# A change to a kernel

A Trainium2 kernel in Tile. Each change is traced through the code before it is run; then its result is given, and at the end why.

## The inputs

From the reference program:

~~~python
D_MODEL = 1024
BATCH = 1
SEQ = 256
DEPTH = 1
EPS = 1e-6
HEAD_DIM = 64
ROPE_THETA = 10000.0
NSA_HEADS = 8
NSA_KV_GROUPS = 2
NSA_GROUP = NSA_HEADS // NSA_KV_GROUPS
NSA_WIDTH = NSA_HEADS * HEAD_DIM
KV_WIDTH = NSA_KV_GROUPS * HEAD_DIM
CMP_BLOCK = 32
CMP_STRIDE = 16
CMP_HIDDEN = 128
SEL_BLOCK = 64
SEL_TOPK = 16
WINDOW = 512
Q_CHUNK = 32
FORCE_BONUS = 1000.0
HGRN_HEADS = 4
HGRN_EXPAND = 128
HGRN_HEAD_V = 128
HGRN_WIDTH = HGRN_HEADS * HGRN_EXPAND
HGRN_V_WIDTH = HGRN_HEADS * HGRN_HEAD_V
HGRN_CHUNK = 32
PEER_HEADS = 8
PEER_NKEYS = 128
PEER_NEXPERTS = PEER_NKEYS * PEER_NKEYS
PEER_QDIM = 256
PEER_TOPK = 16
PEER_TOK_CHUNK = 128
IN_SPLITS = (NSA_WIDTH, KV_WIDTH, KV_WIDTH, KV_WIDTH, KV_WIDTH, KV_WIDTH, KV_WIDTH, 3 * NSA_HEADS, HGRN_WIDTH, HGRN_WIDTH, HGRN_V_WIDTH, HGRN_V_WIDTH, 2 * D_MODEL)
IN_COLS = NSA_WIDTH + 6 * KV_WIDTH + 3 * NSA_HEADS + 2 * HGRN_WIDTH + 2 * HGRN_V_WIDTH + 2 * D_MODEL
kernel_name = 'nsa_hgrn2_peer_hybrid_block'
~~~

The reference program's inputs, by name, type and shape:

~~~text
x: float32 [1, 256, 1024]
c: float32 [1, 1024]
w_ada: float32 [1, 1024, 6144]
b_ada: float32 [1, 6144]
g_mix: float32 [1, 1024]
g_ffn: float32 [1, 1024]
w_in: float32 [1, 1024, 5400]
cmp_pos_k: float32 [1, 32, 64]
cmp_pos_v: float32 [1, 32, 64]
w_ck1: float32 [1, 2048, 128]
w_ck2: float32 [1, 128, 64]
w_cv1: float32 [1, 2048, 128]
w_cv2: float32 [1, 128, 64]
hgrn_lb_logits: float32 [2, 512]
hgrn_out_norm: float32 [1, 128]
w_branch: float32 [1, 2, 512, 1024]
w_out: float32 [1, 1024, 1024]
w_peer_q: float32 [1, 1024, 2048]
peer_sub_keys: float32 [1, 2, 8, 128, 128]
peer_u: float32 [1, 16384, 1024]
peer_v: float32 [1, 16384, 1024]
g_final: float32 [1024]
~~~

## The kernel

This version passes the check below. Parts that the changes do not touch are left out, as marked.

~~~python
from contextlib import ExitStack, nullcontext
from itertools import chain
import numpy as np
import concourse.bass as bass
import concourse.tile as tile
from concourse import mybir
from concourse._compat import with_exitstack
from concourse.masks import make_identity
F32 = mybir.dt.float32
F32R = mybir.dt.float32r
BF = mybir.dt.bfloat16
F16 = mybir.dt.float16
U32 = mybir.dt.uint32
AF = mybir.ActivationFunctionType
OP = mybir.AluOpType
AX = mybir.AxisListType
P = 128
D = 1024
T = 256
ND = D // P
NT = T // P
# ... lines 22 to 27 stand in the diff
NG = 2
# ... lines 29 to 37 stand in the diff
_o = 0
for _n, _w in (("c", 8), ("b", 48), ("gm", 8), ("gf", 8), ("ng", 1), ("lb", 8), ("pk", 16), ("pv", 16),
               ("ck2", 64), ("cv2", 64)):
    _SMALL[_n] = (_o, _w)
    _o += _w
NSMALL = _o
_CONST = {}
_o = 0
for _n, _w in (("cos", 128), ("sin", 128)):
# ... lines 47 to 50 left out
def ap_of(t, offset, dims):
    return bass.AP(tensor=t.tensor, offset=t.offset + offset, ap=[list(t.ap[0])] + dims)
@with_exitstack
def hybrid_block(ctx: ExitStack, tc: tile.TileContext, A):
    nc = tc.nc
    base = ctx.enter_context(tc.tile_pool(name="base", bufs=1))
    stream = ctx.enter_context(tc.tile_pool(name="stream", bufs=4))
    psum = ctx.enter_context(tc.tile_pool(name="psum", bufs=2, space=bass.MemoryType.PSUM))
    pre = ExitStack()
    pp = pre.enter_context(tc.tile_pool(name="pre", bufs=1))
    def ahead_of(name):
        return tc.high_priority(AHEAD[name]) if name in AHEAD else nullcontext()
    def load(src):
        r = stream.tile([P, WMAX], F32, name="raw", bufs=4)
        r = r[:, :src.shape[-1]]
        nc.sync.dma_start(r, src)
        return r
    def split_into(hi, lo, src, hook=None):
        nc.scalar.copy(hi, src)
        trail = lambda: nc.vector.tensor_tensor(lo, src, hi.bitcast(F32), op=OP.subtract)
        (hook or (lambda t: t()))(trail)
    def split_raw(r, into=None, hook=None):
        n = r.shape[-1]
        if into is not None:
            split_into(into[0], into[1], r, hook)
            return into
        hi = stream.tile([P, WMAX], F32R, name="hi", tag="hl", bufs=HL)[:, :n]
        lo = stream.tile([P, WMAX], F32R, name="lo", tag="hl", bufs=HL)[:, :n]
        split_into(hi, lo, r, hook)
        return hi, lo
    def split(src):
        with ahead_of("split"):
            return split_raw(load(src))
    def mm(out, l, r, start, stop):
        nc.tensor.matmul(out, l, r, start=start, stop=stop, skip_group_check=True)
    def mm3(out, lh, ll, rh, rl, start, stop):
        mm(out, lh, rh, start, False)
        mm(out, lh, rl, False, False)
        mm(out, ll, rh, False, stop)
    def pa(name):
        return psum.tile([P, 512], F32, name=name, tag="a", bufs=2)
    def ps(name):
        return psum.tile([P, 512], F32, name=name, tag="s", bufs=2)
    def py(name):
        return psum.tile([P, 512], F32, name=name, tag="y", bufs=4)
    small = base.tile([P, NSMALL], F32, name="small")
    nc.sync.dma_start(small, A["small"])
    S = {n: small[:, o:o + w] for n, (o, w) in _SMALL.items()}
    xT = base.tile([P, ND, T], F32, name="xT")
    for b in range(2):
        nc.sync.dma_start(xT[:, 4 * b:4 * b + 4], A["x"][:, 4 * b:4 * b + 4])
    const = pp.tile([P, NCONST], F32, name="const")
    C = {n: const[:, o:o + w] for n, (o, w) in _CONST.items()}
    ident = base.tile([P, P], F32, name="ident")
    make_identity(nc, ident)
    ones = base.tile([P, P], F32, name="ones")
    nc.vector.memset(ones, 1.0)
    warm = base.tile([P, 1], F32, name="warm")
    epsc = base.tile([P, 1], F32, name="epsc")
    nc.vector.memset(epsc, EPS)
    reset = pp.tile([P, T], F32, name="reset")
# ... lines 112 to 128 stand in the diff
            ada_sum(k, j)
            yield
        nc.vector.tensor_tensor(mod[:, k], mod[:, k], S["b"][:, k * ND:(k + 1) * ND], op=OP.add)
        if k == 4:
            nc.vector.scalar_tensor_tensor(modA[:, 1], mod[:, k], 1.0, S["gf"], op0=OP.add, op1=OP.mult)
    def advance(it, n=1):
        for _ in range(n):
            next(it, None)
    def rsqrt_start(r, ms, sums, scale):
        nc.vector.tensor_scalar(ms, sums, scale, EPS, op0=OP.mult, op1=OP.add)
        nc.scalar.activation(r, sums, AF.Abs_reciprocal_sqrt, bias=epsc, scale=scale)
    def rsqrt_step(r, ms, t):
        nc.vector.tensor_tensor(t, r, r, op=OP.mult)
        nc.vector.scalar_tensor_tensor(t, t, -0.5, ms, op0=OP.mult, op1=OP.mult)
        nc.vector.scalar_tensor_tensor(r, t, 1.5, r, op0=OP.add, op1=OP.mult)
    def rsqrt_to(r, ms, t, sums, scale):
        rsqrt_start(r, ms, sums, scale)
        rsqrt_step(r, ms, t)
    def rsqrt(pool, sums, n, scale, name, tag, bufs):
        ms, r, t = (pool.tile([P, n], F32, name=name + k, tag=tag, bufs=bufs) for k in "mrt")
        rsqrt_to(r, ms, t, sums, scale)
        return r
    def preload(func, after=None):
        nc.scalar.activation(warm, ones[:, 0:1] if after is None else after, func)
    ms_ = tc.manual_schedule()
    ms_.__enter__()
    pss = ps("ssq")
    nc.scalar.activation(cs, S["c"], AF.Sigmoid)
    nc.vector.tensor_tensor(cs, cs, S["c"], op=OP.mult)
    pcr = [py("pcr").rearrange("p (j q) -> p j q", j=4) for b in range(2)]
    for dt in range(ND):
        mm(pcr[dt // 4][:, dt % 4], cs[:, dt:dt + 1].to_broadcast([P, P]), ident, True, True)
    lbt = S["lb"].rearrange("p (r h) -> p r h", r=2)
    lb = base.tile([P, 6, 4], F32, name="lbw")
    nc.vector.tensor_tensor(lb[:, 2], lbt[:, 0], lbt[:, 1], op=OP.max)
    nc.vector.tensor_tensor(lb[:, 3], lbt[:, 0], lb[:, 2], op=OP.subtract)
    nc.vector.tensor_tensor(lb[:, 4], lbt[:, 1], lb[:, 2], op=OP.subtract)
    nc.scalar.activation(lb[:, 3:5], lb[:, 3:5], AF.Exp)
    preload(AF.Abs_reciprocal_sqrt)
    for b in range(2):
        nc.scalar.copy(crow[:, 512 * b:512 * b + 512], pcr[b].rearrange("p j q -> p (j q)"))
    xr = pp.tile([P, ND, T], F32, name="xr", tag="y8", bufs=2)
    for b in range(2):
        x4 = xT[:, 4 * b:4 * b + 4]
        nc.vector.tensor_tensor(xr[:, 4 * b:4 * b + 4], x4, x4, op=OP.mult)
        nc.vector.tensor_tensor(xr[:, 4 * b:4 * b + 2], xr[:, 4 * b:4 * b + 2], xr[:, 4 * b + 2:4 * b + 4], op=OP.add)
        for dt in range(4 * b, 4 * b + 2):
            mm(pss[:, :T], ones, xr[:, dt], dt == 0, dt == 5)
    hh = base.tile([P, ND, T], F32R, name="hh", tag="H", bufs=2)
    hl = base.tile([P, ND, T], F32R, name="hlo", tag="H", bufs=2)
    bg = base.tile([P, ND], F32, name="bg")
    nc.vector.scalar_tensor_tensor(bg, S["b"][:, ND:2 * ND], 1.0, S["gm"], op0=OP.add, op1=OP.mult)
    room = [pp.tile([P, 8, 512], F32, name="wf", tag="mg"), pp.tile([P, 4, 512], F32, name="wf2", tag="y8", bufs=2)]
    room += [pp.tile([P, 2, 512], F32, name="wf3", tag="p4", bufs=3) for i in range(3)]
    room = [t[:, i] for t in room for i in range(t.shape[1])]
    of = [(pa if i < 2 else py)("col").rearrange("p (a c) -> p a c", a=2) for i in range(2 * NG)]
    def f_some(j):
        for i in range(4 * NG):
            w = room[NG * j + i // 4][:, i % 4 * P:i % 4 * P + P]
            mm(of[i // 2][:, i % 2], w, xr[:, j], j == 0 and i % 2 == 0, j == ND - 1)
    def remainder(j):
        nc.vector.tensor_tensor(hl[:, j], xr[:, j], hh[:, j].bitcast(F32), op=OP.subtract)
    for j in range(ND):
        col = slice(j, j + 1)
        ada_sum(1, j)
# ... lines 194 to 231 left out
    ada = chain(ada_col(2), ada_col(4), ada_col(3))
    def tform(w, out, rh=None, rl=None):
        wh, wl = w
        rh, rl = (hh, hl) if rh is None else (rh, rl)
        for dt in range(ND):
            c = slice(dt * P, (dt + 1) * P)
            mm(out, wh[:, c], rh[:, dt], dt == 0, False)
            mm(out, wh[:, c], rl[:, dt], False, False)
        for dt in range(ND):
            c = slice(dt * P, (dt + 1) * P)
            mm(out, wl[:, c], rh[:, dt], False, dt == ND - 1)
    def rowform(src, n=256):
# ... lines 244 to 250 left out
        for hf in range(-(-ND // m)):
            rows = range(m * hf, min(m * hf + m, ND))
            wh, wl = split(src[hf][:, :len(rows) * n])
# ... lines 254 to 310 left out
    def queries(i):
# ... lines 312 to 315 left out
        pt = ps("pqT").rearrange("p (j a t) -> p j a t", j=2, a=NT)
# ... lines 317 to 322 left out
    R = {}
    def k_transpose(rot, name):
        kT[name] = pp.tile([P, 2, T], F32, name="kT" + name)
        nc.gpsimd.memset(kT[name], 0.0)
        pt = ps("pk").rearrange("p (a t) -> p a t", a=4)
        for tt in range(NT):
# ... lines 329 to 332 left out
    def cmp_rows(dup, pos, name):
        pt = ps("pc").rearrange("p (g t) -> p g t", g=2)
# ... lines 335 to 337 left out
        r = pp.tile([P, 16, 2, 15], F32, name="R" + name, tag="t2k", bufs=T2K)
# ... lines 339 to 348 left out
        R[name] = (rh, rl)
# ... lines 350 to 355 left out
        for tt in range(NT):
# ... lines 357 to 374 left out
        for tt in range(NT):
# ... lines 376 to 386 left out
    def compress(name):
        ph = ps("ph")
        rh, rl = R[name]
        for hf in range(2):
# ... lines 391 to 403 left out
        pt = ps("pht")
# ... lines 405 to 437 left out
    def softmax_gate(pS, nh, nk, prob, g24, clamp):
        st = pp.tile([P, 4, 8], F32, name="st", bufs=4)
# ... lines 440 to 444 left out
        for h in range(nh):
            nc.scalar.activation(prob[:, h], pS[:, h], AF.Exp, bias=st[:, 1, h:h + 1], scale=0.125,
                                 accum_out=st[:, 2, h:h + 1])
# ... lines 448 to 455 left out
    def attend(tt, bi, br, g):
# ... lines 457 to 459 left out
        if tt not in pos_:
            pos_[tt] = py("po").rearrange("p (j t) -> p j t", j=4)
        po = pos_[tt]
# ... lines 463 to 473 left out
        for kb in range(tt + 1):
            pt = ps("pT").rearrange("p (h t) -> p h t", h=4)
# ... lines 476 to 481 left out
    def attend_cmp(tt):
        assert done.count(tt) == 4
        qs = slice(tt * P, (tt + 1) * P)
        po = pos_[tt]
# ... lines 486 to 492 left out
        pt = ps("pTc").rearrange("p (g t) -> p g t", g=4)
# ... lines 494 to 510 left out
        nc.scalar.activation(f, f, AF.Identity, scale=-1.0, bias=ones[:, 0:1])
# ... lines 512 to 514 left out
        nc.scalar.activation(ki, bcum, AF.Exp, scale=-1.0)
# ... lines 516 to 524 left out
    def within():
        ke, ki = rec["ke"], rec["ki"]
        rec["ker"] = ker = pp.tile([P, NT, 4, P], F32, name="ker", tag="ker")
        for tt in range(NT):
            s = slice(tt * P, (tt + 1) * P)
            pt = ps("pke").rearrange("p (h t) -> p h t", h=4)
# ... lines 531 to 552 left out
    def recur(c):
        tt, cc = c // 4, c % 4
        if cc == 0:
            rec["po"] = py("poh").rearrange("p (h t) -> p h t", h=4)
        po, eb, ker, v = rec["po"], rec["eb"], rec["ker"], hv[0]
        if cc == 0:
            for h in range(4):
                mm(po[:, h], v[:, tt, h * P:(h + 1) * P], AT[tt][:, h], h == 0, False)
        rs = slice(32 * cc, 32 * cc + 32)
        if c > 0:
            for h in range(4):
                mm(po[:, h, rs], state[0][:, h], qd[h // 2][:, h % 2, c * 32:(c + 1) * 32], False, cc == 3 and h == 3)
        if c < 7:
            pkv = py("pkv").rearrange("p (h t) -> p h t", h=4)
# ... lines 567 to 570 left out
            if c == 0:
                nc.scalar.copy(new, pkv)
            else:
                for h in range(4):
                    nc.vector.scalar_tensor_tensor(new[:, h], state[0][:, h], eb[:, h, c * 32 + 31:c * 32 + 32],
                                                   pkv[:, h], op0=OP.mult, op1=OP.add)
            state[0] = new
        if cc == 3:
            oraw[tt] = pp.tile([P, 4, P], F32, name="oraw", tag="t2b", bufs=5)
            nc.scalar.copy(oraw[tt], po)
    def recur_norm(tt):
        s = slice(tt * P, (tt + 1) * P)
        on = oraw[tt]
        sq = pp.tile([P, 512], F32, name="sqh", tag="t2k", bufs=T2K)
        nc.scalar.activation(sq, on.rearrange("p h t -> p (h t)"), AF.Square)
        pq = ps("pq")
        mm(pq, ones, sq, True, True)
# ... lines 588 to 591 left out
        split_into(ohh[:, :, s], ohl[:, :, s], on)
    count = {}
    for ch in ORDER:
        i = count.get(ch, 0)
# ... lines 596 to 603 left out
        elif ch == "a":
            advance(ada)
        elif ch == "M":
# ... lines 607 to 609 left out
        elif ch.isdigit():
# ... lines 611 to 615 left out
                    attend(j // 5, *((2, "w", 0), (2, "w", 1), (1, "s", 0), (1, "s", 1))[j % 5])
        else:
            with ahead_of(ch):
                {"f": forget, "p": lambda: rec_query(i), "g": lambda: rec_gate(i), "q": lambda: queries(0),
                 "Q": lambda: queries(1), "K": keys_cs, "W": keys_w, "V": values_cs, "h": lambda: rec_value(0),
                 "H": lambda: rec_value(1), "x": lambda: compress("k"), "X": lambda: compress("v"),
                 "c": compressed_k, "C": compressed_v, "d": decays, "e": within, "r": lambda: recur(i)}[ch]()
    assert n_merge == 8 and count["r"] == 8 and count["p"] == count["g"] == 2
    preload(AF.Abs_reciprocal_sqrt, mg[:, 15, 0:1])
# ... lines 625 to 650 stand in the diff
        return ready[used[0] - 1]
    with ahead_of("br"):
        prefetch()
        prefetch()
    ctx.enter_context(tc.manual_schedule())
    yh = pp.tile([P, ND, T], F32R, name="yh", tag="y8", bufs=2)
    yl = pp.tile([P, ND, T], F32R, name="yl", tag="y8", bufs=2)
    for cp in range(4):
        pb = []
        for br, (zh, zl) in enumerate(((oah, oal), (ohh, ohl))):
            wh, wl = take()
            o = pa("pbr").rearrange("p (a t) -> p a t", a=2)
            for a in range(2):
                for kt in range(4):
                    c = slice(kt * 256 + a * P, kt * 256 + a * P + P)
                    mm3(o[:, a], wh[:, c], wl[:, c], zh[:, kt], zl[:, kt], kt == 0, kt == 3)
            yb = pp.tile([P, 2, T], F32, name="yb%d" % br, tag="t2k", bufs=T2K)
            pb.append(yb)
            def evac(trail):
                nc.vector.tensor_tensor(yb, o, mg[:, 8 * br + 2 * cp:8 * br + 2 * cp + 2], op=OP.mult)
                if br == 1:
                    nc.vector.tensor_tensor(pb[0], pb[0], pb[1], op=OP.add)
                    nc.scalar.copy(yh[:, 2 * cp:2 * cp + 2], pb[0])
                trail()
            prefetch(evac)
            if 2 * cp + br in ADA_BR:
                advance(ada)
        nc.vector.tensor_tensor(yl[:, 2 * cp:2 * cp + 2], pb[0], yh[:, 2 * cp:2 * cp + 2].bitcast(F32), op=OP.subtract)
    pss = ps("ssq2")
    hx = base.tile([P, ND, T + 2], F32R, name="hx", tag="H", bufs=2)
    hy = base.tile([P, ND, T + 2], F32R, name="hy", tag="H", bufs=2)
    def pair(name, n, zh, zl, before_last=None):
        o = [py(name)[:, :n] for j in range(2)]
        w = [take(), take()]
        for dt in range(ND):
            c = slice(dt * P, (dt + 1) * P)
            for j in range(2):
                mm(o[j], w[j][0][:, c], zh[:, dt], dt == 0, False)
            mm(o[0], w[0][1][:, c], zh[:, dt], False, False)
            for j in range(2):
                mm(o[j], w[j][0][:, c], zl[:, dt], False, j == 0 and dt == ND - 1)
        for dt in range(ND):
            mm(o[1], w[1][1][:, dt * P:(dt + 1) * P], zh[:, dt], False, dt == ND - 1)
        return o
    prefetch()
    sqa = None
    for j in range(ND):
        if j == 0:
            o2 = pair("pout", T, yh, yl)
        if j > 1:
            o = pa("pout")[:, :T]
            tform(take(), o, yh, yl)
# ... lines 703 to 705 left out
        def evac(trail):
            nc.vector.scalar_tensor_tensor(xT[:, j], o, mod[:, 2, j:j + 1], xT[:, j], op0=OP.mult, op1=OP.add)
            nc.scalar.activation(hx[:, j, :T], xT[:, j], AF.Identity, scale=A1)
            trail()
            nc.vector.scalar_tensor_tensor(hy[:, j, :T], xT[:, j], A1, hx[:, j, :T].bitcast(F32), op0=OP.mult,
                                           op1=OP.subtract)
        prefetch(evac)
        sq = pp.tile([P, T], F32, name="sq", tag="t2k", bufs=T2K)
        nc.scalar.activation(sq, xT[:, j], AF.Square)
        if j == 0:
            sqa = sq
        else:
            sqn = pp.tile([P, T], F32, name="sqa", tag="t2k", bufs=T2K)
            nc.vector.tensor_tensor(sqn, sqa, sq, op=OP.add)
            sqa = sqn
        if j == 3:
            advance(ada, 99)
            shc = base.tile([P, ND, 2], F32, name="shc")
            nc.vector.memset(shc, 0.0)
            nc.vector.tensor_copy(shc[:, :, 0], mod[:, 3])
            nc.scalar.copy(hx[:, :, T:], shc)
            nc.vector.tensor_tensor(hy[:, :, T:], shc, hx[:, :, T:].bitcast(F32), op=OP.subtract)
    prefetch()
    o2 = pair("pq16", T + 2, hx, hy)
    mm(pss[:, :T], ones, sqa, True, True)
    prefetch()
    r2t = [base.tile([P, T], F32, name="r2%d" % i) for i in range(1)]
    r2 = r2t[0]
    t2 = [pp.tile([P, T], F32, name="r2" + k, tag="r1k", bufs=3) for k in "mt"]
# ... lines 735 to 751 stand in the diff
    i1T = pe.tile([P, T], F16, name="i1T")
    i2T = pe.tile([P, T], F16, name="i2T")
    gth = pe.tile([P, T], F16, name="gth")
    gtl = pe.tile([P, T], F16, name="gtl")
    iota = pe.tile([P, P, 4], F16, name="iota")
# ... lines 757 to 768 stand in the diff
        for b in range(4):
            o = py("psc").rearrange("p (h k) -> p h k", h=4)
            for h in range(4):
                hp = 4 * b + h
# ... lines 773 to 778 stand in the diff
        for v, m, i in rows:
            nc.vector.max_index(i[:, 0:8], m[:, 0:8], v)
        for v, m, i in rows:
            nc.vector.match_replace(v, m[:, 0:8], v, -3.0e38)
        yield 1.2
        for v, m, i in rows:
            nc.vector.max(m[:, 8:16], v)
        for v, m, i in rows:
            nc.vector.max_index(i[:, 8:16], m[:, 8:16], v)
        yield 0.8
    def topk(tt, sco):
        s = slice(tt * P, (tt + 1) * P)
        vals = sc(256).rearrange("p (h p2 k) -> p h p2 k", h=8, p2=2)
        idx = sc(256).bitcast(U32).rearrange("p (h p2 k) -> p h p2 k", h=8, p2=2)
        for h in range(8):
            yield from top16([(sco[:, 2 * h + i], vals[:, h, i], idx[:, h, i]) for i in range(2)])
        nc.vector.tensor_tensor(comb[:, :, :64].rearrange("p h (i j) -> p h i j", i=4),
                                vals[:, :, 0, 0:4, None].to_broadcast([P, 8, 4, 16]),
                                vals[:, :, 1, None, :].to_broadcast([P, 8, 4, 16]), op=OP.add)
        nc.vector.tensor_tensor(comb[:, :, 64:].rearrange("p h (i j) -> p h i j", i=12),
                                vals[:, :, 0, 4:16, None].to_broadcast([P, 8, 12, 4]),
                                vals[:, :, 1, None, 0:4].to_broadcast([P, 8, 12, 4]), op=OP.add)
        top = sc(128).rearrange("p (h k) -> p h k", h=8)
        pos = sc(128).bitcast(U32).rearrange("p (h k) -> p h k", h=8)
        for h in range(0, 8, 2):
            yield from top16([(comb[:, h + i], top[:, h + i], pos[:, h + i]) for i in range(2)])
# ... lines 805 to 810 left out
        nc.vector.scalar_tensor_tensor(fi, fi, -12.0, f4, op0=OP.add, op1=OP.max)
        nc.vector.tensor_scalar(f4, fi, 16.0, None, op0=OP.mult)
        nc.vector.tensor_scalar(ft, fi, 4.0, 48.0, op0=OP.mult, op1=OP.add)
        nc.vector.tensor_tensor(f4, f4, ft, op=OP.min)
        ij = sc(128).bitcast(F16).rearrange("p (a n) -> p a n", a=2)
        nc.vector.tensor_copy(ij[:, 0], fi)
        nc.vector.tensor_tensor(ij[:, 1], fp, f4, op=OP.subtract)
        yield 1.4
        ix16 = sc(128).bitcast(F16).rearrange("p (h p2 k) -> p h p2 k", h=8, p2=2)
        nc.vector.tensor_copy(ix16, idx)
        sel = sc(256).rearrange("p (a n) -> p a n", a=2)
        for a in range(2):
            nc.vector.tensor_tensor(oh, ij[:, a, :, None].to_broadcast([P, P, 16]),
                                    rank[:, None, :].to_broadcast([P, P, 16]), op=OP.is_equal)
            yield 2.2
            oh4 = oh.rearrange("p (h k) r -> p h k r", h=8)
            nc.vector.tensor_tensor(oh4, oh4, ix16[:, :, a, None, :].to_broadcast([P, 8, 16, 16]), op=OP.mult)
            yield 1.14
            nc.vector.tensor_reduce(sel[:, a], oh, axis=AX.X, op=OP.add)
            yield 2.2
        g = sc(128).rearrange("p (h k) -> p h k", h=8)
        gs = sc(8)
        nc.vector.tensor_tensor(g, top, top[:, :, 0:1].to_broadcast([P, 8, 16]), op=OP.subtract)
        nc.scalar.activation(g, g, AF.Exp)
        yield 0.2
        yield 1.4
        nc.vector.tensor_reduce(gs, g, axis=AX.X, op=OP.add)
        nc.vector.reciprocal(gs, gs)
# ... lines 839 to 844 stand in the diff
        nc.tensor.transpose(pt[:, 1], sel[:, 1], ident)
        nc.tensor.transpose(pt[:, 2], g.rearrange("p h k -> p (h k)"), ident)
        yield 0.0
        nc.scalar.copy(i1T[:, s], pt[:, 0])
        nc.scalar.copy(i2T[:, s], pt[:, 1])
        nc.scalar.copy(gth[:, s], pt[:, 2])
# ... lines 851 to 935 stand in the diff
        while budget[0] > 0:
            c = next(it, None)
# ... lines 938 to 958 stand in the diff
        nc.scalar.copy(bq[:, j:j + 1], o[:, T:T + 1])
        nc.scalar.activation(qp[:, j], qp[:, j], AF.Identity, bias=bq[:, j:j + 1])
    query(0, o2[0], lambda: None)
    before = o2[1]
    for j in range(2, 17):
        o = before
        if j < 16:
            before = py("pq16")[:, :T + 2]
            tform(take(), before, hx, hy)
            prefetch(lambda trail: query(j - 1, o, trail))
        else:
            query(j - 1, o, lambda: None)
        if j == 4:
            nc.sync.dma_start(keys, A["keys"])
        if 3 <= j < 7:
            k = 2 * (j - 3)
            nc.vector.tensor_tensor(h2[:, k:k + 2], xT[:, k:k + 2], r2[:, None, :].to_broadcast([P, 2, T]), op=OP.mult)
# ... lines 976 to 1037 stand in the diff
    ang = np.arange(T, dtype=np.float32)[:, None] * inv[None, :]
    cos = np.cos(ang).astype(np.float32)
    sin = np.sin(ang).astype(np.float32)
    cosf = np.concatenate([cos, cos], 1).reshape(NT, P, 64).transpose(1, 0, 2).reshape(P, 128)
    sinf = np.concatenate([-sin, sin], 1).reshape(NT, P, 64).transpose(1, 0, 2).reshape(P, 128)
    p = np.arange(P)
    mask = np.zeros((P, 256), np.float32)
    mask[:, 128:][p[None, :] > p[:, None]] = NEG
    maskc = np.full((NT, P, 32), NEG, np.float32)
    for tt in range(NT):
# ... lines 1048 to 1050 left out
    maskc = maskc.transpose(1, 0, 2).reshape(P, 64)
    blk = ((p[:, None] // 32 == p[None, :] // 32) & (p[:, None] <= p[None, :])).astype(np.float32)
    return np.concatenate([cosf, sinf], 1).astype(np.float32), np.concatenate([mask, maskc, blk], 1).astype(np.float32)
def _layout(inp):
    a = {k: np.asarray(v) for k, v in inp.items()}
    out = {}
    out["x"] = a["x"][0].T.reshape(ND, P, T).transpose(1, 0, 2)
    col = lambda v: v.reshape(-1, P).T
    pos = lambda v: v.reshape(16, 2, 64).transpose(1, 2, 0).reshape(P, 16)
    w = a["w_in"][0]
    heads = list(HEADS)
    q = w[:, 0:512].reshape(D, 8, 64)[:, heads].reshape(D, 512)
    kc, vc, ks, vs, kw, vw = (w[:, 512 + 128 * i:640 + 128 * i] for i in range(6))
    gl = w[:, 1280:1304].reshape(D, 8, 3).transpose(0, 2, 1).reshape(D, 24)
    hq, hf, hi, hg = (w[:, 1304 + 512 * i:1816 + 512 * i] for i in range(4))
    mg = w[:, 3352:5400]
    out["small"] = np.concatenate([
        col(a["c"][0]), col(a["b_ada"][0]), col(a["g_mix"][0]), col(a["g_ffn"][0]), col(a["hgrn_out_norm"][0]),
# ... lines 1069 to 1076 stand in the diff
    out["w_vg"] = np.concatenate([vg, np.zeros((P, 280), vg.dtype)], 1).reshape(P, 3, 840).transpose(1, 0, 2)
    tcol = lambda m: m.reshape(ND, P, -1, P).transpose(2, 1, 0, 3).reshape(-1, P, 1024)
    out["w_col"] = tcol(np.concatenate([hf, hq, hg, mg], 1))
    out["w_first"] = np.concatenate([hf, hq, hg], 1).reshape(ND, P, 3, 512).transpose(2, 0, 1, 3)
    for n in ("k", "v"):
        out["w_c" + n] = (a["w_c%s1" % n][0].reshape(2, 8, 2, 64, P).transpose(0, 2, 3, 1, 4).reshape(2, P, 1024))
    wb = a["w_branch"][0]
    b0 = wb[0].reshape(8, 64, D)[heads].reshape(512, D)
    out["w_br"] = np.stack([b0, wb[1]]).reshape(2, 4, P, 4, 256).transpose(0, 3, 2, 1, 4).reshape(2, 4, P, 1024)
    out["w_out"] = tcol(a["w_out"][0])
# ... lines 1087 to 1095 stand in the diff
    from concourse.bass_utils import run_bass_kernel_spmd as _run
    nc = _bacc.Bacc("TRN2", target_bir_lowering=False, num_devices=1)
    arrays, args = {}, {}
    for name, a in _layout(inputs).items():
        arrays[f"in_{name}_dram"] = a
        args[name] = nc.dram_tensor(f"in_{name}_dram", a.shape, mybir.dt.from_np(a.dtype), kind="ExternalInput").ap()
    args["out"] = nc.dram_tensor("out_0_dram", (T, D), F32, kind="ExternalOutput").ap()
    with tile.TileContext(nc) as tc:
        hybrid_block(tc, args)
    r = _run(nc, [arrays], core_ids=[0])
    return r.results[0]["out_0_dram"].reshape(1, T, D)
~~~

## The check

Each version is built for the chip and then run in the instruction-level simulator with its race detector on. The run must end, and the outputs must be finite and agree with the reference within bounds. A version can fail by a data race, a semaphore race, a deadlock, NaN or inf, wrong values, a read of memory that it has not written, or a refusal by the build. The simulator fills memory that was never written with NaN and refuses most reads of bytes that still belong to an earlier tile. Tile gives a tile its slot at its first write; tiles of one tag take their slots in the order in which the code first writes them, while other ready work may be reordered; a deadlock over slots is found when the kernel is built.

## Change 1, to the kernel above

~~~diff
--- before.py
+++ after.py
@@ -22,6 +22,9 @@
 EPS = 1e-6
 NEG = -1e30
 GS = 2.0 ** 14
+DT = 192
+NS = T - DT
+NJ = P * NS // P
 WMAX = 1024
 T2K = 6
 HL = 6
@@ -29,9 +32,7 @@
 ORDER = "hafpHgpaadgeaWQaaarVrKaqarrararXrxaCacr2301NM45a8M76aM9aaMMaaMaMaaaMa"
 AHEAD = dict(C=400, K=60, W=10, X=30, br=60, c=200, d=10, f=100, p=10, rn=30, split=30, x=10)
 ADA_BR = [0,1,2,3]
-KA = 34
-BU = 1.4
-BV = 1.2
+BU = 2.3
 TC = 8
 HEADS = (0, 4, 1, 5, 2, 6, 3, 7)
 _SMALL = {}
@@ -112,17 +113,12 @@
     nc.vector.memset(reset, 1.0)
     nc.vector.memset(ap_of(reset, 0, [[32, 8], [1, 1]]), 0.0)
     cs = base.tile([P, ND], F32, name="cs")
-    crow = pp.tile([P, D], F32, name="crow")
+    crow = base.tile([P, D], F32, name="crow")
     mod = base.tile([P, 6, ND], F32, name="mod")
     modA = base.tile([P, 2, ND], F32, name="modA")
-    def ada_step(acc, dt, first):
-        r = load(A["ada"][dt])
-        if first:
-            nc.vector.tensor_scalar(acc, r, cs[:, dt:dt + 1], None, op0=OP.mult)
-        else:
-            nc.vector.scalar_tensor_tensor(acc, r, cs[:, dt:dt + 1], acc, op0=OP.mult, op1=OP.add)
-    def ada_sum(k, j):
-        r = load(A["ada_t"][k, j])
+    def ada_sum(k, j, r=None):
+        if r is None:
+            r = load(A["ada_t"][k, j])
         nc.vector.scalar_tensor_tensor(r, r, 1.0, crow, op0=OP.mult, op1=OP.mult, accum_out=mod[:, k, j:j + 1])
     def ada_col(k):
         for j in range(ND):
@@ -625,26 +621,33 @@
     srcs = [A["w_br"][br, cp] for cp in range(4) for br in range(2)] + [A["w_out"][j] for j in range(ND)]
     srcs += [A["w_pq"][j] for j in range(16)]
     n_pre = len(srcs)
-    srcs += [A["u"][k] for k in range(P)] + [A["v"][k] for k in range(P)]
-    ready, last, ahead = [], [], []
+    ready, ahead = [], []
+    tabs = [A["u"][k] for k in range(P)] + [A["v_row"][k * P:(k + 1) * P] for k in range(P)]
+    held = []
     used = [0]
+    def table_ahead():
+        i = len(held)
+        if i >= len(tabs):
+            return
+        tag = "raw" if i % 5 in (0, 3) or i < 3 else "hl"
+        r = stream.tile([P, WMAX], F32, name="tab", tag=tag, bufs=4 if tag == "raw" else HL)
+        nc.sync.dma_start(r, tabs[i])
+        held.append(r)
     def load_ahead():
         i = len(ready) + len(ahead)
         if i < len(srcs):
             ahead.append(load(srcs[i]))
+        elif len(held) < 3:
+            table_ahead()
     def prefetch(hook=None):
         i = len(ready)
         if i >= len(srcs):
+            if hook is not None:
+                hook(lambda: None)
             return
         while len(ahead) < 1:
             load_ahead()
-        into = None
-        k = i - (len(srcs) - 4)
-        if k >= 0:
-            if k == 0:
-                last.append(pe.tile([P, 8, D], F32R, name="last", tag="ga"))
-            into = [last[0][:, 2 * k + a] for a in range(2)]
-        ready.append(split_raw(ahead.pop(0), into, hook))
+        ready.append(split_raw(ahead.pop(0), None, hook))
         load_ahead()
     def take():
         used[0] += 1
@@ -735,17 +738,14 @@
     rsqrt_to(r2, t2[0], t2[1], pss[:, :T], 1.0 / D)
     pre.close()
     pe = ctx.enter_context(tc.tile_pool(name="peer", bufs=1, reuse_waits="tile"))
-    GB = pe.tile([P, (P - KA) * T], F32, name="gb")
-    ga = pe.tile([P, KA, T], F32, name="ga", tag="ga")
-    gb = GB.rearrange("p (k t) -> p k t", t=T)
-    scr = GB[:, (64 - KA) * T:]
-    def G(k, n):
-        assert k >= KA or k + n <= KA
-        return gb[:, k - KA:k - KA + n] if k >= KA else ga[:, k:k + n]
-    off = [0]
-    def sc(n, shape=None, dt=F32):
-        a = scr[:, off[0]:off[0] + n]
+    GB = pe.tile([P, P * DT], F32, name="gb")
+    W = GB.rearrange("p (k t) -> p k t", t=DT)
+    h2 = pe.tile([P, ND, T], F32, name="h2")
+    off = [P * DT - 15900]
+    def sc(n, dt=F32):
+        a = GB[:, off[0]:off[0] + n]
         off[0] += n
+        assert off[0] <= P * DT
         return a
     keys = sc(2048)
     qp = sc(16 * T).rearrange("p (h t) -> p h t", h=16)
@@ -757,12 +757,16 @@
     nc.gpsimd.iota(iota, pattern=[[1, P], [0, 4]], base=0, channel_multiplier=0, allow_small_or_imprecise_dtypes=True)
     rank = sc(64).bitcast(F16)[:, :16]
     nc.gpsimd.iota(rank, pattern=[[1, 16]], base=0, channel_multiplier=0, allow_small_or_imprecise_dtypes=True)
-    h2 = GB[:, :ND * T].rearrange("p (a t) -> p a t", a=ND)
     bq = sc(16)
     u4, u2 = sc(128).bitcast(U32), sc(128).bitcast(U32)
     comb = sc(896).rearrange("p (h k) -> p h k", h=8)
     fp, f4, fi, ft = sc(128), sc(128), sc(128), sc(128)
     oh = sc(1024).bitcast(F16).rearrange("p (n r) -> p n r", r=16)
+    own = pe.tile([P, 2, P], F32, name="own")
+    pairs = pe.tile([P, 2, NJ], F32, name="pairs")
+    act = pe.tile([P, 2, NJ], F32, name="act")
+    hrow = pe.tile([P, D], F32, name="hrow")
+    two = pe.tile([P, NS], F32, name="two")
     def scores(tt):
         s = slice(tt * P, (tt + 1) * P)
         sco = sc(2048).rearrange("p (h k) -> p h k", h=16)
@@ -773,6 +777,7 @@
                 mm(o[:, h], qp[:, hp, s], keys[:, hp * P:(hp + 1) * P], h == 0, True)
             nc.scalar.copy(sco[:, 4 * b:4 * b + 4], o)
         return sco
+    n_first = [0]
     def top16(rows):
         for v, m, i in rows:
             nc.vector.max(m[:, 0:8], v)
@@ -839,6 +844,12 @@
         nc.vector.tensor_scalar(gs, gs, GS, None, op0=OP.mult)
         nc.vector.tensor_tensor(g, g, gs[:, :, None].to_broadcast([P, 8, 16]), op=OP.mult)
         yield 0.6
+        if tt == NT - 1:
+            nc.vector.scalar_tensor_tensor(own[:, 0].bitcast(U32), sel[:, 1], float(P), sel[:, 0], op0=OP.mult,
+                                           op1=OP.add)
+            nc.vector.tensor_copy(own[:, 1], g.rearrange("p h k -> p (h k)"))
+            spread()
+            n_first[0] = 1
         yield 1.4
         pt = ps("pidx").rearrange("p (a t) -> p a t", a=4)
         nc.tensor.transpose(pt[:, 0], sel[:, 0], ident)
@@ -851,85 +862,107 @@
         yield 1.4
         nc.vector.tensor_tensor(gtl[:, s], pt[:, 2], gth[:, s], op=OP.subtract)
         yield 0.3
-    def g_phase(hf):
-        n = T // TC
+    def spread():
+        nc.vector.tensor_copy(pairs[NS:], own[NS:, :, NJ:])
+        nc.gpsimd.dma_start(pairs[:NS], own[NS:, :, :NJ])
+    gat = []
+    def room():
+        if not gat:
+            for i in range(2):
+                g = base.tile([P, 2, D], F32, name="gat", tag="H", bufs=2)
+                gat.extend((g[:, 0], g[:, 1]))
+        gat.append(gat.pop(0))
+        return gat[-1]
+    def fetch(table, j):
+        r = room()
+        nc.gpsimd.indirect_dma_start(out=r, out_offset=None, in_=A[table],
+                                     in_offset=bass.IndirectOffsetOnAxis(ap=pairs[:, 0, j:j + 1].bitcast(U32), axis=0))
+        return r
+    def ada_last(j):
+        r = room()
+        nc.gpsimd.dma_start(r, A["ada_t"][5, j])
+        return r
+    AHEAD_G = 3
+    def sparse():
+        todo = [("u_row", j) for j in range(NJ)] + [(None, j) for j in range(ND)] + [("v_row", j) for j in range(NJ)]
+        came = []
+        def get():
+            if todo:
+                what, j = todo.pop(0)
+                came.append((what, j, ada_last(j) if what is None else fetch(what, j)))
+        for i in range(AHEAD_G):
+            get()
+        while came:
+            what, j, r = came.pop(0)
+            if what == "u_row":
+                nc.vector.scalar_tensor_tensor(r, r, 1.0, hrow, op0=OP.mult, op1=OP.mult,
+                                               accum_out=act[:, 0, j:j + 1])
+                if j == NJ - 1:
+                    nc.scalar.activation(act[:, 0], act[:, 0], AF.Gelu_apprx_tanh)
+            elif what is None:
+                ada_sum(5, j, r)
+                if j == 0:
+                    nc.vector.scalar_tensor_tensor(act[:, 1], act[:, 0], 1.0 / GS, pairs[:, 1], op0=OP.mult,
+                                                   op1=OP.mult)
+                if j == ND - 1:
+                    nc.vector.tensor_tensor(mod[:, 5], mod[:, 5], S["b"][:, 5 * ND:], op=OP.add)
+            elif j == 0:
+                nc.vector.tensor_scalar(acc[0], r, act[:, 1, j:j + 1], None, op0=OP.mult)
+            else:
+                nc.vector.scalar_tensor_tensor(acc[0], r, act[:, 1, j:j + 1], acc[0], op0=OP.mult, op1=OP.add)
+            get()
+            yield 1.25
+    acc = [hrow]
+    n_gated, n_keys = [0], [0]
+    def g_phase():
+        n = DT // TC
         ab, po = {}, {}
         def tok(x, c, m):
             x = x[:, c * TC:(c + 1) * TC].rearrange("p (b t) -> p b t", t=4)
             return x[:, :, None, :].to_broadcast([P, TC // 4, m, 4])
+        io = iota[:, None].to_broadcast([P, TC // 4, P, 4])
         for c in range(n + 2):
             if c < n:
-                oe = pe.tile([P, TC // 4, 64, 4], F16, name="oe", bufs=1)
-                nc.vector.tensor_tensor(oe, iota[:, None, 64 * hf:64 * hf + 64].to_broadcast([P, TC // 4, 64, 4]),
-                                        tok(i2T, c, 64), op=OP.is_equal)
+                oe = pe.tile([P, TC // 4, P, 4], F16, name="oe", bufs=1)
+                nc.vector.tensor_tensor(oe, io, tok(i2T, c, P), op=OP.is_equal)
                 oa = pe.tile([P, TC // 4, P, 4], F16, name="oa", bufs=2)
-                nc.vector.tensor_tensor(oa, iota[:, None].to_broadcast([P, TC // 4, P, 4]), tok(i1T, c, P),
-                                        op=OP.is_equal)
-                ob = pe.tile([P, 2, TC // 4, 64, 4], F16, name="ob", bufs=2)
-                nc.vector.tensor_tensor(ob[:, 0], oe, tok(gth, c, 64), op=OP.mult)
-                nc.vector.tensor_tensor(ob[:, 1], oe, tok(gtl, c, 64), op=OP.mult)
+                nc.vector.tensor_tensor(oa, io, tok(i1T, c, P), op=OP.is_equal)
+                yield 1.4
+                ob = pe.tile([P, 2, TC // 4, P, 4], F16, name="ob", bufs=2)
+                nc.vector.tensor_tensor(ob[:, 0], oe, tok(gth, c, P), op=OP.mult)
+                nc.vector.tensor_tensor(ob[:, 1], oe, tok(gtl, c, P), op=OP.mult)
                 ab[c] = (oa, ob)
-            yield 1.6
+            yield 1.4
             if 0 < c <= n:
                 oa, ob = ab.pop(c - 1)
-                po[c - 1] = ps("pG").rearrange("p (t k) -> p t k", k=64)
-                for t in range(TC):
-                    for a in range(2):
-                        mm(po[c - 1][:, t], oa[:, t // 4, :, t % 4], ob[:, a, t // 4, :, t % 4], a == 0, a == 1)
+                po[c - 1] = []
+                for b in range(TC // 4):
+                    o = ps("pG").rearrange("p (t k) -> p t k", k=P)
+                    po[c - 1].append(o)
+                    for t in range(4):
+                        for a in range(2):
+                            mm(o[:, t], oa[:, b, :, t], ob[:, a, b, :, t], a == 0, a == 1)
             if c > 1:
-                g = po.pop(c - 2).rearrange("p t k -> p k t")
-                for k, m in ((0, KA), (KA, 64 - KA)) if hf == 0 else ((0, 64),):
-                    w = G(64 * hf + k, m)[:, :, (c - 2) * TC:(c - 1) * TC]
-                    nc.vector.scalar_tensor_tensor(w, g[:, k:k + m], 1.0 / GS, w, op0=OP.mult, op1=OP.mult)
-                yield 0.62
-    tail = GB
-    x2 = tail[:, 0:2048].rearrange("p (a c) -> p a c", a=NT)
-    gf = tail[:, 2048:3072]
-    gfin = tail[:, 3072:4096]
-    bf = tail[:, 4096:5120]
-    out_sb = tail[:, 5120:7168].rearrange("p (a c) -> p a c", a=NT)
-    acc = tail[:, 7168:8192]
-    st = pe.tile([P, 32], F32, name="st")
-    def late():
-        nc.sync.dma_start(gfin, bass.AP(tensor=A["g_final"].tensor, offset=A["g_final"].offset, ap=[[0, P], [1, D]]))
-        nc.sync.dma_start(bf, bass.AP(tensor=A["b_gf"].tensor, offset=A["b_gf"].offset, ap=[[0, P], [1, D]]))
-        preload(AF.Abs_reciprocal_sqrt)
-        for dt in range(ND):
-            ada_step(acc, dt, dt == 0)
-            yield 2.4
-        yield 1.2
-        for c in range(2):
-            cs_ = slice(c * 512, (c + 1) * 512)
-            o = ps("pgf")
-            mm(o, ones, acc[:, cs_], True, True)
-            yield 1.2
-            nc.vector.tensor_tensor(gf[:, cs_], o, bf[:, cs_], op=OP.add)
-        for n in range(NT):
-            for b in range(2):
-                o = ps("px2").rearrange("p (a c) -> p a c", a=4)
-                for j in range(4):
-                    nc.tensor.transpose(o[:, j], xT[:, 4 * b + j, n * P:(n + 1) * P], ident)
-                nc.scalar.copy(x2[:, n, 512 * b:512 * b + 512], o.rearrange("p a c -> p (a c)"))
-                yield 1.2
-    def gated(n, c):
-        p = slice(c * 512, (c + 1) * 512)
-        y = Y[2 * n + c]
-        nc.vector.tensor_tensor(out_sb[:, n, p], y, gf[:, p], op=OP.mult)
-        nc.vector.tensor_tensor(x2[:, n, p], x2[:, n, p], out_sb[:, n, p], op=OP.add)
-        nc.scalar.activation(y, x2[:, n, p], AF.Square, accum_out=st[:, 2 * n + c:2 * n + c + 1])
-        if n * c == 0:
-            nc.vector.tensor_tensor(out_sb[:, n, p], x2[:, n, p], gfin[:, p], op=OP.mult)
-    def finish(n):
-        ss, ms, r, t = (st[:, 4 + 4 * n + i:5 + 4 * n + i] for i in range(4))
-        nc.vector.tensor_tensor(ss, st[:, 2 * n:2 * n + 1], st[:, 2 * n + 1:2 * n + 2], op=OP.add)
-        rsqrt_to(r, ms, t, ss, 1.0 / D)
-        for c in range(2):
-            p = slice(c * 512, (c + 1) * 512)
-            if n * c == 0:
-                nc.scalar.activation(out_sb[:, n, p], out_sb[:, n, p], AF.Copy, scale=r)
-            else:
-                nc.vector.scalar_tensor_tensor(out_sb[:, n, p], x2[:, n, p], r, gfin[:, p], op0=OP.mult, op1=OP.mult)
-            nc.sync.dma_start(A["out"][n * P:(n + 1) * P, p], out_sb[:, n, p])
+                kd = n_keys[0]
+                for b, o in enumerate(po.pop(c - 2)):
+                    g = o.rearrange("p t k -> p k t")
+                    t0 = (c - 2) * TC + 4 * b
+                    if kd:
+                        w = W[:, :kd, t0:t0 + 4]
+                        nc.vector.scalar_tensor_tensor(w, g[:, :kd], 1.0 / GS, w, op0=OP.mult, op1=OP.mult)
+                    if kd < P:
+                        nc.scalar.activation(W[:, kd:, t0:t0 + 4], g[:, kd:], AF.Copy, scale=1.0 / GS)
+                n_gated[0] = (c - 1) * TC
+                yield 1.0
+    def gelu(k, o):
+        nd = n_gated[0]
+        if nd:
+            g = pe.tile([P, 2, DT], F32, name="gl", bufs=2)
+            nc.scalar.activation(g[:, :, :nd], o[:, :, :nd], AF.Gelu_apprx_tanh)
+            nc.vector.tensor_tensor(W[:, k:k + 2, :nd], g[:, :, :nd], W[:, k:k + 2, :nd], op=OP.mult)
+        if nd < DT:
+            nc.scalar.activation(W[:, k:k + 2, nd:], o[:, :, nd:], AF.Gelu_apprx_tanh)
+        n_keys[0] = k + 2
     budget = [0.0]
     def spend(it, more):
         budget[0] = min(budget[0] + more, 4.0)
@@ -938,21 +971,6 @@
             if c is None:
                 return
             budget[0] -= c
-    W = {}
-    def w_split(k, n):
-        if k == 0:
-            wh = stream.tile([P, WMAX], F32R, name="w0", tag="hl", bufs=HL)
-            wh = wh.rearrange("p (a k t) -> p a k t", a=2, t=T)
-        else:
-            wh = base.tile([P, ND, T], F32R, name="wh", tag="H", bufs=2).rearrange("p (a k) t -> p a k t", a=2)
-        split_into(wh[:, 0, :n], wh[:, 1, :n], G(k, n))
-        for i in range(n):
-            W[k + i] = (wh[:, 0, i], wh[:, 1, i])
-    def part(n, c, k, a, first, last):
-        s = slice(n * P, (n + 1) * P)
-        cs_ = slice(c * 512, (c + 1) * 512)
-        vh, vl = ready[n_pre + P + k]
-        mm(Y[2 * n + c], W[k][1 if a == 1 else 0][:, s], (vl if a == 2 else vh)[:, cs_], first, last)
     def query(j, o, trail):
         nc.vector.tensor_tensor(qp[:, j], o[:, :T], r2, op=OP.mult)
         trail()
@@ -976,62 +994,95 @@
         if 5 <= j < 13:
             k = j - 5
             nc.scalar.activation(h2[:, k], h2[:, k], AF.Identity, scale=modA[:, 1, k:k + 1], bias=mod[:, 3, k:k + 1])
-    hh = base.tile([P, ND, T], F32R, name="hh", tag="H", bufs=2)
-    hl = base.tile([P, ND, T], F32R, name="hlo", tag="H", bufs=2)
-    for j in range(ND):
-        nc.vector.tensor_copy(hh[:, j], h2[:, j])
-        nc.vector.tensor_tensor(hl[:, j], h2[:, j], hh[:, j].bitcast(F32), op=OP.subtract)
+    while len(held) < 10:
+        table_ahead()
     sco = [scores(0), scores(1)]
-    work = None
+    h2d = pe.tile([P, ND, 2, NS], F32, name="h2d", tag="oa", bufs=2)
+    nc.vector.tensor_tensor(two, ident[:, :NS], ident[:, NS:], op=OP.add)
+    nc.scalar.copy(h2d, h2[:, :, None, DT:].to_broadcast([P, ND, 2, NS]))
+    work = chain(topk(1, sco[1]), topk(0, sco[0]), g_phase())
+    rows = sparse()
     for k in range(P):
         if k % 2 == 0:
-            o = pa("pu").rearrange("p (a t) -> p a t", a=2)
-        tform(take(), o[:, k % 2])
-        prefetch()
+            o = pa("pu")[:, :2 * DT].rearrange("p (a t) -> p a t", a=2)
+        r = held[k]
+        for dt in range(ND):
+            mm(o[:, k % 2], r[:, dt * P:(dt + 1) * P], h2[:, dt, :DT], dt == 0, dt == ND - 1)
+        table_ahead()
+        if k == 0:
+            for b in range(2):
+                pt = ps("phr").rearrange("p (a c) -> p a c", a=4)
+                for j in range(4):
+                    nc.tensor.transpose(pt[:, j], h2d[:, 4 * b + j].rearrange("p a t -> p (a t)"), ident)
+                nc.scalar.copy(hrow[:, 512 * b:512 * b + 512], pt.rearrange("p a c -> p (a c)"))
         if k % 2:
-            nc.scalar.activation(G(k - 1, 2), o, AF.Gelu_apprx_tanh)
-        if k == 0:
-            work = chain(topk(0, sco[0]), topk(1, sco[1]))
-        if k == 64:
-            advance(work, 9999)
-            work = g_phase(0)
-            budget[0] = 0.0
-        if k == P - 3:
-            advance(work, 9999)
-            w_split(0, 2)
-            work = g_phase(1)
-            advance(work, 1)
-        elif k < P - 3:
-            spend(work, BU)
-    Y = [py("Y%d" % i) for i in range(4)]
-    budget[0] = 0.0
-    w_split(2, 4)
+            gelu(k - 1, o)
+        if n_first[0]:
+            if n_gated[0] in (0, DT) or k % 2:
+                advance(rows)
+        spend(work, BU - (1.25 if n_first[0] and (n_gated[0] in (0, DT) or k % 2) else 0.0))
+    advance(work, 9999)
+    Y = [py("Y%d" % i).rearrange("p (a t) -> p a t", a=2) for i in range(4)]
+    def part(j, k, first, last):
+        mm(Y[j // 2][:, j % 2, :DT], held[P + k][:, j * P:(j + 1) * P], W[:, k], first, last)
+    tail = GB
+    x2 = tail[:, 0:2048].rearrange("p (a t) -> p a t", a=ND)
+    gfin = tail[:, 2048:3072]
+    out_sb = tail[:, 3072:5120].rearrange("p (a c) -> p a c", a=NT)
+    junk = tail[:, 5120:5632]
+    st = pe.tile([P, 32], F32, name="st")
     for k in range(P - 4):
-        for a in range(2):
-            for n in range(NT):
-                for c in range(2):
-                    part(n, c, k, a, k == 0 and a == 0, False)
+        for j in range(ND):
+            part(j, k, k == 0 and j % 2 == 0, False)
+        table_ahead()
+        if k < 110 and k % 8 != 7:
+            advance(rows, 2 if k < 30 and k % 2 else 1)
+        elif k >= 110:
+            advance(rows, 9)
+        if k == 40:
+            nc.sync.dma_start(gfin, bass.AP(tensor=A["g_final"].tensor, offset=A["g_final"].offset,
+                                            ap=[[0, P], [1, D]]))
+            preload(AF.Abs_reciprocal_sqrt)
+    advance(rows, 9999)
+    for j in range(ND):
+        mm(Y[j // 2][:, j % 2, DT:], acc[0][:, j * P:(j + 1) * P], two, False, False)
+    R = {}
+    def rows_of(j):
         for n in range(NT):
-            for c in range(2):
-                part(n, c, k, 2, False, False)
-        prefetch()
-        if k >= P - 6:
-            prefetch()
-        if k % 4 == 3:
-            if k == 59:
-                advance(work, 9999)
-                work = late()
-                budget[0] = 0.0
-            w_split(k + 3, min(4, P - k - 3))
-        spend(work, BV)
-    for i in range(2 * NT):
-        n, c = i // 2, i % 2
+            b = j // 4
+            if j % 4 == 0:
+                R[n, b] = (pa if n == 0 else ps)("pr").rearrange("p (a c) -> p a c", a=4)
+            nc.tensor.transpose(R[n, b][:, j % 4], x2[:, j, n * P:(n + 1) * P], ident)
+    def squares(n, b, a, m, i):
+        nc.scalar.activation(junk[:, :m * P].rearrange("p (a c) -> p a c", c=P), R[n, b][:, a:a + m], AF.Square,
+                             accum_out=st[:, 4 * n + i:4 * n + i + 1])
+    for j in range(ND):
         for k in range(P - 4, P):
-            for a in range(3):
-                part(n, c, k, a, False, k == P - 1 and a == 2)
-        gated(n, c)
-        if c:
-            finish(n)
+            part(j, k, False, k == P - 1)
+        if j:
+            rows_of(j - 1)
+        nc.vector.scalar_tensor_tensor(x2[:, j], Y[j // 2][:, j % 2], mod[:, 5, j:j + 1], xT[:, j], op0=OP.mult,
+                                       op1=OP.add)
+        for n in range(NT):
+            if j == 4:
+                squares(n, 0, 0, 4, 0)
+                nc.vector.tensor_tensor(out_sb[:, n, :512], R[n, 0].rearrange("p a c -> p (a c)"), gfin[:, :512],
+                                        op=OP.mult)
+            elif j > 5:
+                squares(n, 1, (0, 2)[j - 6], (2, 1)[j - 6], j - 5)
+    rows_of(ND - 1)
+    for n in range(NT):
+        squares(n, 1, 3, 1, 3)
+    for n in range(NT):
+        ss, ms, r, t = (st[:, 8 + 4 * n + i:9 + 4 * n + i] for i in range(4))
+        nc.vector.tensor_reduce(ss, st[:, 4 * n:4 * n + 4], axis=AX.X, op=OP.add)
+        rsqrt_to(r, ms, t, ss, 1.0 / D)
+        nc.scalar.activation(out_sb[:, n, :512], out_sb[:, n, :512], AF.Copy, scale=r)
+        nc.vector.scalar_tensor_tensor(out_sb[:, n, 512:], R[n, 1].rearrange("p a c -> p (a c)"), r, gfin[:, 512:],
+                                       op0=OP.mult, op1=OP.mult)
+        for c in range(2):
+            p = slice(c * 512, (c + 1) * 512)
+            nc.sync.dma_start(A["out"][n * P:(n + 1) * P, p], out_sb[:, n, p])
 def _constants():
     half = 32
     inv = (np.float32(10000.0) ** (-np.arange(half, dtype=np.float32) / np.float32(half))).astype(np.float32)
@@ -1069,8 +1120,7 @@
         a["hgrn_lb_logits"].reshape(2, 4, P).transpose(2, 0, 1).reshape(P, 8), pos(a["cmp_pos_k"][0]),
         pos(a["cmp_pos_v"][0]), a["w_ck2"][0], a["w_cv2"][0]], 1)
     out["const"], out["masks"] = _constants()
-    out["ada"] = a["w_ada"][0][:, 5 * D:].reshape(ND, P, D)
-    out["ada_t"] = a["w_ada"][0][:, :5 * D].T.reshape(5, ND, P, D)
+    out["ada_t"] = a["w_ada"][0].T.reshape(6, ND, P, D)
     rows = np.concatenate([q, kc, ks, kw, vw, hi], 1)
     out["w_row"] = rows.reshape(2, 4, P, 6, 256).transpose(3, 0, 2, 1, 4).reshape(6, 2, P, 1024)
     vg = np.concatenate([vc, vs, gl], 1).reshape(ND, P, 280).transpose(1, 0, 2).reshape(P, ND * 280)
@@ -1087,9 +1137,9 @@
     out["w_pq"] = tcol(a["w_peer_q"][0])
     out["keys"] = a["peer_sub_keys"][0].transpose(3, 1, 0, 2).reshape(P, 2048)
     out["u"] = a["peer_u"][0].reshape(P, P, ND, P).transpose(1, 3, 2, 0).reshape(P, P, 1024)
-    out["v"] = a["peer_v"][0].reshape(P, P, 1024).transpose(1, 0, 2)
+    out["u_row"] = a["peer_u"][0].reshape(P, P, 1024).transpose(1, 0, 2).reshape(P * P, 1024)
+    out["v_row"] = a["peer_v"][0].reshape(P, P, 1024).transpose(1, 0, 2).reshape(P * P, 1024)
     out["g_final"] = a["g_final"]
-    out["b_gf"] = a["b_ada"][0, 5 * D:]
     return {k: np.ascontiguousarray(v) for k, v in out.items()}
 def kernel(**inputs):
     import concourse.bacc as _bacc
~~~

### Trace

1. The hunks in order.
   - Constants DT=192, NS=64, NJ=64; KA and BV go; BU=2.3.
   - `crow` moves from `pp` to `base`; `ada_sum` takes an optional `r`; `ada_step` goes.
   - Tables are no longer split: `held` holds raw F32 rows under tags "raw" (4) and "hl" (6).
   - `GB` becomes P*DT floats with view `W`; `h2` gets its own tile; new `own`, `pairs`, `act`, `hrow`, `two`.
   - `topk` gains the `spread` call; new `room`, `fetch`, `sparse`; `g_phase` covers 192 tokens with two "pG" banks per chunk; new `gelu`.
   - The U loop, V loop and tail are rewritten: Y is now transposed. The host layout gains `u_row`, `v_row` and a six-part `ada_t`.

2. Does the prefetch end lose a query? `srcs` now has 8+8+16=32 entries. When `i >= len(srcs)`, `hook(lambda: None)` still runs, so `query` and its `trail()` execute. Closed there.

3. Space, in bytes per partition.
   - `pe`: GB 98304, h2 8192, four index tiles 2048, iota 1024, own 1024, pairs 512, act 512, hrow 4096, two 256, tag "oa" 2×4096 (h2d is the largest), oe 2048, ob 8192, gl 3072, st 128. Sum 137600.
   - Stream is 40960. Printed base tiles with crow come to about 32384. Total 210944, against about 208 KiB.
   - The old version has pe 143488, base 28288 and stream 40960, which is 212736. Since that was built, unseen base tiles can add at most about 100, so the new total stays near 211,000. It fits.

4. Scratch: `off` starts at 24576-15900=8676.
   - Fixed pieces: 2048+4096+64+16+256+896+512+1024=8912; two `sco` 4096; each `topk` 256+256+128+128+128+128+256+128+8=1416, twice 2832. Total 15840, below 15900. The left-out lines 805 to 810 could allocate more, but nothing printed shows it.

5. Does `gelu` overwrite live scratch? W[:,k] begins at 192k.
   - `keys` starts at k=45 and `qp` ends at 14820, k=77; both are last read by `scores`, traced before the loop. `rank` and later pieces start at k=77.
   - Printed yields give about 42 per `topk`. The first ends near k=18 at 2.3 per trip. Then 2.3-1.25=1.05 per trip finishes the second near k=59. Tracing of top-k ends before pair 76,77 is written, with around 18 trips to spare. `g_phase` writes `W[:, kd:]` only after both, by `chain`. Closed.

6. Are gate and gelu each applied once? At a chunk, `kd=n_keys[0]`: rows below kd already hold gelu and are multiplied by g/GS; rows from kd get g/GS by ACT. Later `gelu` multiplies tokens `:nd` and stores plain gelu for `nd:`. There is no yield between reading kd and setting `n_gated`. First chunk at kd≈62, tokens 0..7; last chunk tokens 184..191. `advance(work, 9999)` completes it, so every W element of 128×192 is written.

7. Could "pG" deadlock? Iteration c writes two new "s" tiles for c-1 while those of c-2 fill both slots. PE waits for the DVE and ACT reads of c-2. Those reads need only PE work of c-2 and earlier `gelu` results, and they are the next traced work on their engines. No edge returns to the waiting matmul, so the wait ends.

8. Could the table ring deadlock? By the end of `while len(held) < 10`, raw tables 0,1,2,3,5,8 have been requested with four slots. The DMA of 5 waits on SP for table 0's matmuls at k=0. Those need tables of lower index, `h2`, and nothing queued behind on SP; `keys` was loaded at j==4. In the loop, table i never waits for a higher index, and PE consumes in index order. The earlier code already requests a fourth hi/lo pair before `pair("pq16")` with six slots, so a release traced later is accepted; here too the wait graph is acyclic.

9. Expert indices: `own[:, 0]` = sel1*128+sel0, written as U32. `u_row` is `transpose(1, 0, 2)`, so row = i2*128+i1, which agrees. Values stay below 2^14 and are exact. `pairs` copies F32 to F32, so the small bit patterns are carried as subnormals; no printed rule flushes them, and the Trainium skill does not say that a VectorE copy would. The range is legal.

10. Pair placement: tokens 192..255 are partitions 64..127 of tt=1. `pairs[64:]` takes slots 64..127, the DMA puts slots 0..63 on partitions 0..63. `h2d` duplicates the 64 tokens, so the transposed `hrow` has token p%64 on partition p. `two` adds partitions t and t+64. All three agree. The SBUF-side DMA starts its partitions in dim 0, as the DMA page of the Trainium skill requires.

11. `room` ring: four halves of two "H" tiles, three in flight. Item i+3 lands in the half of i-1, whose read is already traced. `hx`/`hy` finish with the last query, before `n_first` is set. The names `room` and `R` are rebound only after the old closures have run. `hrow` is reused as accumulator only after all 64 u reads on the same DVE, and eight ada items lie between. `act[:,1]` is formed at ada j=0, after the GELU.

12. `ada_t` part 5, row block j, times persistent `crow` gives mod[:,5,j]; the bias slice 40:48 has eight columns. Correct.

13. PSUM bits for Y: `start` only at k=0 for even j. Per the PSUM page of the Trainium skill this clears the whole bank's bits, so odd j overwrites first, and columns DT: are also clear when the `two` matmuls arrive. Those overwrite without NaN. Final parts add to columns :192 only, and no start intervenes. The U bank's second start clears a finished group, which keeps its data.

14. Tail aliasing: `gfin` covers floats 2048..3071, W rows 10..15, loaded after k=40. x2, out_sb and junk reach 5632, row 29; the last parts read rows 124..127. Tile sees these overlaps inside GB and orders them.

15. Final rows: `rows_of(j-1)` fills R before the squares at j=4, 6, 7 and after. Columns 0..3 of each `st` group are all written before `tensor_reduce`. R uses two "a" and two "s" banks, Y four "y". Operands are F32 with F32, PSUM reads are on ACT and DVE only, and each DVE operation has one PSUM input.

16. Forecast: no certain fault appears. The riskiest new access is `gelu` writing W over the top-k scratch, closed by the budget in `spend(work, BU - ...)` finishing top-k near k=59 before row 77. Remaining doubt lies in forward slot waits and the index bits carried as F32. A pass is expected.

Verdict before the run: it passes the check (chance of passing: 82 in 100).

### Result

The version passed the check. It also gave the right result on a Trainium2 chip.

## Why change 1 passed

A near version read memory that it had not written, or went out of bounds:

~~~text
RuntimeError: Attempt to read data for sbuf tensor gb_2988 (id: 395) accessed memory that's potentially conflicting with
  - yb0_2484 (line 668, id: 325)
  - sq_2833 (line 714, id: 374)
~~~

From that version to this one:

~~~diff
--- before.py
+++ after.py
@@ -643,4 +643,6 @@
         i = len(ready)
         if i >= len(srcs):
+            if hook is not None:
+                hook(lambda: None)
             return
         while len(ahead) < 1:
~~~

The riskiest place is the end of the weight list. `srcs` now holds 8+8+16 = 32 entries. The printed `prefetch` calls before the query loop number 2+8+1+8+1+1 = 21, and trips j=2..15 add 14, making 35. The calls at j=13, 14 and 15 therefore meet `if i >= len(srcs):`. The deferred `query(j - 1, o, trail)` lives inside the hook, and the added `hook(lambda: None)` still runs it.

In the near version the bare `return` dropped it. By this count `query(12)` to `query(14)` never ran. `qp[:, 12]` to `qp[:, 14]`, which lie inside `GB`, stayed unwritten, yet `scores` reads all sixteen through `qp[:, hp, s]`.

The message fits: a read of `gb` meets bytes of `yb0` and `sq`, tiles of the closed `pre` pool. It names neither reader nor column; in the printed code the `scores` matmuls are the first to read those columns.

Previously `srcs` went on with 256 table entries, so these calls never reached the early return. The deciding rule, from the code, is that a hook carrying required work must run even when nothing is left to prefetch. The message shows the cost.

The trace in hindsight. Step 2 decided it: it named the hook line and the `query` behind it, though without counting which trips reach it.

Step 6 is false: "First chunk at kd≈62". Top-k ends near k=59, and six yields of 1.4 come before the first gate. That is 8.4 at 1.05 per trip, so kd is about 68 to 70, which is harmless.

Steps 3 to 5 rested partly on left-out lines for base tiles, scratch and yields. Step 9 left the subnormal index copy open, and the right result on the chip settles it for this input. The passing build settles the slot-wait doubts of steps 7 and 8. Step 16 ranked the scratch overwrite as riskiest; the passing run shows no fault there.

To carry over. When a work list is shortened and its prefetch helper also runs deferred work through a hook, count the calls against the new length and check that the early return still runs the hook.
